# A change to a kernel

A Trainium2 kernel in Tile for eight cores. Each change is traced through the code before it is run; then its result is given, and at the end why.

## The inputs

From the reference program:

~~~python
D_MODEL = 1024
BATCH = 1
SEQ = 512
DEPTH = 2
N_MEM = 256
N_A_LAYERS = DEPTH // 2
N_B_LAYERS = DEPTH - N_A_LAYERS
QBLOCK = 128
TOK_HEADS = 12
HEAD_DIM = 64
MEM_HEADS = 4
MEM_HEAD_DIM = 64
TOK_WIDTH = TOK_HEADS * HEAD_DIM
MEM_WIDTH = MEM_HEADS * MEM_HEAD_DIM
MIX_WIDTH = TOK_WIDTH + MEM_WIDTH
MLA_Q_RANK = 256
MLA_KV_RANK = 128
MLA_NOPE = 64
MLA_ROPE = 32
MLA_V = HEAD_DIM
ROPE_THETA = 10000.0
MLA_IN = MLA_Q_RANK + MLA_KV_RANK + MLA_ROPE + MEM_WIDTH
NSA_GROUPS = 2
NSA_HPG = TOK_HEADS // NSA_GROUPS
NSA_BRANCHES = 3
CMP_LEN = 32
CMP_STRIDE = 16
CMP_HIDDEN = 256
SEL_LEN = 64
SEL_TOPK = 16
WINDOW = 512
NSA_IN = TOK_WIDTH + TOK_HEADS * NSA_BRANCHES + MEM_WIDTH
NSA_KV = NSA_BRANCHES * 2 * NSA_GROUPS * HEAD_DIM
D_FF = 2816
DN_ALPHA = (2 * DEPTH) ** 0.25
DN_BETA = (8 * DEPTH) ** -0.25
LN_EPS = 1e-5
RMS_EPS = 1e-6
NEG = -1e30
FORCE_BONUS = 1e4
kernel_name = "yoco_mla_nsa_macaron_deepnorm_mem"
_drawn_inputs = setup_float32
def setup_float32(seed: int = 0) -> dict:
    key = jax.random.key(0)
    ks = jax.random.split(key, 20)
    def nrm(k, shape, fan_in, gain=1.0):
        return jax.random.normal(k, shape, jnp.float32) * (gain * fan_in ** -0.5)
    def gain(k, shape):
        return 1.0 + 0.02 * jax.random.normal(k, shape, jnp.float32)
    return {
        "x": jax.random.normal(ks[0], (BATCH, SEQ, D_MODEL), jnp.float32),
        "mem": jax.random.normal(ks[1], (BATCH, N_MEM, D_MODEL), jnp.float32),
        "ln_g": gain(ks[2], (DEPTH, 3, D_MODEL)),
        "ln_b": 0.02 * jax.random.normal(ks[3], (DEPTH, 3, D_MODEL), jnp.float32),
        "ffn_w_gu": nrm(ks[4], (DEPTH, 2, D_MODEL, 2 * D_FF), D_MODEL),
        "ffn_w_down": nrm(ks[5], (DEPTH, 2, D_FF, D_MODEL), D_FF, DN_BETA),
        "w_mem_kv": nrm(ks[6], (DEPTH, D_MODEL, 2 * MEM_WIDTH), D_MODEL),
        "w_out": nrm(ks[7], (DEPTH, MIX_WIDTH, D_MODEL), MIX_WIDTH, DN_BETA),
        "mla_w_in": nrm(ks[8], (N_A_LAYERS, D_MODEL, MLA_IN), D_MODEL),
        "mla_q_norm_g": gain(ks[9], (N_A_LAYERS, MLA_Q_RANK)),
        "mla_kv_norm_g": gain(ks[10], (N_A_LAYERS, MLA_KV_RANK)),
        "mla_w_uq": nrm(ks[11], (N_A_LAYERS, MLA_Q_RANK, TOK_HEADS * (MLA_NOPE + MLA_ROPE)), MLA_Q_RANK),
        "mla_w_ukv": nrm(ks[12], (N_A_LAYERS, MLA_KV_RANK, TOK_HEADS * (MLA_NOPE + MLA_V)), MLA_KV_RANK),
        "nsa_w_in": nrm(ks[13], (N_B_LAYERS, D_MODEL, NSA_IN), D_MODEL),
        "nsa_w_kv": nrm(ks[14], (D_MODEL, NSA_KV), D_MODEL),
        "cmp_pos": 0.1 * jax.random.normal(ks[15], (2, CMP_LEN, HEAD_DIM), jnp.float32),
        "cmp_w1": nrm(ks[16], (2, CMP_LEN * HEAD_DIM, CMP_HIDDEN), CMP_LEN * HEAD_DIM),
        "cmp_b1": 0.02 * jax.random.normal(ks[17], (2, CMP_HIDDEN), jnp.float32),
        "cmp_w2": nrm(ks[18], (2, CMP_HIDDEN, HEAD_DIM), CMP_HIDDEN),
    }
def setup_float32(seed=0):
    import zlib
    import numpy as np
    out = dict(_drawn_inputs(seed))
    spreads = {}
    factors = {'mla_q_norm_g': 8.0,
     'mla_kv_norm_g': 8.0,
     'cmp_pos': 5.886,
     'cmp_b1': 28.247,
     'mem': 3.036,
     'w_mem_kv': 2.87}
    for name, (base, spread) in spreads.items():
        noise = np.random.default_rng([zlib.crc32(name.encode()), seed]).standard_normal(out[name].shape)
        drawn = base * np.exp(spread * noise) if base else spread * noise
        out[name] = __import__('jax').numpy.asarray(drawn.astype(out[name].dtype))
    for name, factor in factors.items():
        out[name] = (out[name] * factor).astype(out[name].dtype)
    return out
def setup_inputs():
    return {k: jnp.asarray(v).astype(jnp.bfloat16) for k, v in setup_float32(0).items()}
~~~

## The kernel

This version passes the check below. Parts that the changes do not touch are left out, as marked.

~~~python
import math
from contextlib import contextmanager
import ml_dtypes
import numpy as np
from concourse import bass, mybir
from concourse.libnrt import (
    PhysicalAddress,
    get_dma_mask_from_physical,
    logical_to_physical_core_id,
)
BF = mybir.dt.bfloat16
FH = mybir.dt.float16
F32 = mybir.dt.float32
I32 = mybir.dt.int32
ACT = mybir.ActivationFunctionType
OP = mybir.AluOpType
AX = mybir.AxisListType
BF_NP = ml_dtypes.bfloat16
ALPHA = 4.0 ** 0.25
LN_EPS = 1e-5 / (ALPHA * ALPHA)
RMS_EPS = 1e-6
NEG = -1e30
AHEAD = 3
PREWARM = 32
LEAD = 10.0
FUSE = ('down',)
def input_shard_spec():
    return {
        "mla_w_uq": (None, None, ("core_b", "hbm")),
        "mla_w_ukv": (None, None, ("core_b", "hbm")),
        "ffn_w_down": (None, None, ("core_b", "hbm"), None),
    }
def alibi_slopes(n):
    def pow2(k):
        start = 2.0 ** (-8.0 / k)
        return [start ** (i + 1) for i in range(k)]
    c = 2 ** math.floor(math.log2(n))
    s = pow2(c) + pow2(2 * c)[0::2][: n - c]
    return np.asarray(s, np.float32)
def consts():
    q = np.arange(128)
    key = np.arange(256)
# ... lines 43 to 84 left out
def route(arm, xor, avoid=0):
    base = arm.logical - arm.logical % 8
    rank = arm.logical % 8
    dst = logical_to_physical_core_id(base + (rank ^ xor), arm.node_id_4 & 1, trn_type="TRN2")
    mask = get_dma_mask_from_physical(arm.pa.phys, dst) & ~avoid
    pa = PhysicalAddress.from_phys(dst)
    return rank, pa.rid, pa.pnc, mask
def low(mask, n):
    found = [e for e in range(16) if mask >> e & 1][:n]
    assert len(found) == n
    return sum(1 << e for e in found)
LINK = {1: 0.85, 2: 1.25, 4: 1.45}
NBANKS = 7
FILLS = 4
FILL_LIFE = 4.0
TICK = 3.0
ENTRY = 3800
def _shape_of(shape, pattern, sizes):
    def parse(side):
        out, group = [], None
        for tok in side.replace("(", " ( ").replace(")", " ) ").split():
            if tok == "(":
                group = []
            elif tok == ")":
                out.append(group)
                group = None
            elif group is None:
                out.append([tok])
            else:
                group.append(tok)
        return out
    lhs, rhs = (parse(x) for x in pattern.split("->"))
    dims = dict(sizes)
    for group, size in zip(lhs, shape):
        unknown = [n for n in group if n not in dims]
        known = math.prod(dims[n] for n in group if n in dims)
        if unknown:
            dims[unknown[0]] = size // known
    return tuple(math.prod(dims[n] for n in group) for group in rhs)
class T:
    def __init__(self, shape, dt, make, key=None, gen=0, bufs=1, psum=False, group=None):
        self.shape, self.dt, self.make = tuple(shape), dt, make
        self.key, self.gen, self.bufs, self.psum, self.group = key, gen, bufs, psum, group
        self.dead = False
        self.real, self.users, self.writes, self.reads = None, [], [], []
    def get(self):
        if self.real is None:
            self.real = self.make()
        return self.real
    def __getitem__(self, idx):
        return V(self, (), self.shape, None)[idx]
class V:
    def __init__(self, base, chain, shape, box):
        self.base, self.chain, self.shape, self.box = base, chain, shape, box
    def __getitem__(self, idx):
        idx = idx if isinstance(idx, tuple) else (idx,)
        idx = idx + (slice(None),) * (len(self.shape) - len(idx))
        shape, box = [], []
        for i, n in zip(idx, self.shape):
            if isinstance(i, slice):
                lo, hi, step = i.indices(n)
                shape.append(max(0, -(-(hi - lo) // step)))
                box.append((lo, hi))
            else:
                box.append((i, i + 1))
        return V(self.base, self.chain + (("i", idx),), tuple(shape), self.box or tuple(box))
    def rearrange(self, pattern, **sizes):
        return V(self.base, self.chain + (("r", pattern, sizes),), _shape_of(self.shape, pattern, sizes), self.box)
    def bcast(self, axis, n):
        return V(self.base, self.chain + (("b", axis, n),), self.shape[:axis] + (n,) + self.shape[axis:], self.box)
    def resolve(self):
        x = self.base.get()
        for c in self.chain:
            if c[0] == "b":
                x = x.unsqueeze(c[1])
                x = x.broadcast_to([c[2] if i == c[1] else k for i, k in enumerate(x.shape)])
                continue
            x = x[c[1]] if c[0] == "i" else x.rearrange(c[1], **c[2])
        return x
def _meet(a, b):
    return all(x[0] < y[1] and y[0] < x[1] for x, y in zip(a, b))
def _real(x):
    return x.resolve() if isinstance(x, V) else x
class Op:
    def __init__(self, ways, outs, ins, lat):
        self.ways = ways
        self.eng = next(iter(ways)) if len(ways) == 1 else None
        self.dur = min(d for _, d in ways.values())
        self.outs, self.ins, self.lat = outs, ins, lat
        self.preds, self.succs, self.news, self.prio = {}, [], [], 0.0
        self.fill, self.until, self.fills = 0, None, []
        self.cols = int(self.dur / PE_COL)
class Recorder:
    GAP = {"PE": 0.17, "DVE": 0.15, "ACT": 0.17, "POOL": 0.2, "SP": 0.1}
    def __init__(self):
        self.ops, self.gens, self.lead, self.open = [], {}, 0.0, None
        self.filler = None
    def tile(self, pool, shape, dt, name, tag=None, bufs=None, psum=None, group=None, key=None):
        tag = tag or name
        kw = {} if bufs is None or psum is not None else {"bufs": bufs}
        make = lambda: pool.tile(shape, dt, tag=psum or tag, name=name, **kw)
        hist = self.gens.setdefault((id(pool), key or tag), [])
        t = T(shape, dt, make, (id(pool), key or tag), len(hist), bufs or 1, psum is not None, group)
        hist.append(t)
        return t
    def add(self, eng, emit, outs, ins, dur, lat=0.0):
        return self.add_any({eng: (emit, dur)}, outs, ins, lat)
    @contextmanager
    def fuse(self, kind):
        if kind not in FUSE:
            yield
            return
        self.open = []
        yield
        parts, self.open = self.open, None
        [eng] = {next(iter(p[0])) for p in parts}
        emits = [p[0][eng][0] for p in parts]
        def emit():
            for e in emits:
                e()
        def union(views):
            boxes = {}
            for v in views:
                box = boxes.get(v.base, v.box)
                boxes[v.base] = tuple((min(a, c), max(b, d)) for (a, b), (c, d) in zip(box, v.box))
            return [V(t, (), t.shape, box) for t, box in boxes.items()]
        self.add(eng, emit, union([v for p in parts for v in p[1]]), union([v for p in parts for v in p[2]]), sum(p[0][eng][1] for p in parts))
    def add_any(self, ways, outs, ins, lat=0.0):
        if self.open is not None:
            return self.open.append((ways, outs, ins))
        op = Op(ways, outs, ins, lat)
        eng = op.eng
        op.lead = self.lead
        for v, write in [(v, True) for v in outs] + [(v, False) for v in ins]:
            t = v.base
            if not t.users:
                op.news.append(t)
                hist = self.gens.get(t.key)
                if hist and t.gen >= t.bufs:
                    for u in hist[t.gen - t.bufs].users:
                        self._dep(op, u)
            for u, box, w in t.writes + (t.reads if write or t.psum else []):
                if u is op:
                    continue
                if not write and not w and eng and u.eng == eng:
                    continue
                if _meet(box, v.box) or (t.psum and (not eng or u.eng != eng or (w and write))):
                    self._dep(op, u)
            (t.writes if write else t.reads).append((op, v.box, write))
            if not t.users or t.users[-1] is not op:
                t.users.append(op)
        self.ops.append(op)
        if self.filler and eng != "PE" and not lat:
            for v in outs:
                n = math.prod(v.shape[1:])
                if not v.base.psum and v.base.dt in (FH, BF) and v.shape[0] == 128 and n >= 128:
                    self._spawn(v)
        return op
    def _spawn(self, v):
        n = math.prod(v.shape[1:])
        if n > 512:
            return
        for _ in range(FILLS):
            op = Op({"PE": (lambda: self.filler(v, n), n * PE_COL)}, [], [], 0.0)
            op.fill, op.lead = n, 0.0
            op.src = v.base
            on = self.ops[-1] if not self.ops[-1].fill else self.ops[-1].producer
            op.producer = on
            op.preds[on] = None
            on.fills.append(op)
            self.ops.append(op)
    def _dep(self, op, on):
        if on is not op and on not in op.preds:
            op.preds[on] = None
            on.succs.append(op)
    def _gap(self, a, b):
        if a.eng == b.eng and a.eng in ("PE", "POOL"):
            return a.lat
        return a.lat + self.GAP.get(a.eng, 0.17)
    def schedule(self):
        for op in reversed(self.ops):
            op.prio = op.dur + max((self._gap(op, s) + s.prio for s in op.succs), default=0.0)
        left = {op: len(op.preds) for op in self.ops}
        at = {op: 0.0 for op in self.ops}
        users_left = {}
        for op in self.ops:
            for v in {id(v.base): v.base for v in list(op.outs) + list(op.ins)}.values():
                if v.psum:
                    users_left[v] = users_left.get(v, 0) + 1
        engines = {e: [] for e in ("PE", "DVE", "ACT", "POOL", "SP")}
        free = dict.fromkeys(engines, 0.0)
        sp_next = 0
        sp_ops = [op for op in self.ops if op.eng == "SP"]
        for op in self.ops:
            if not left[op] and op.eng != "SP":
                for e in op.ways:
                    engines[e].append(op)
        banks = [0.0] * NBANKS
        held, order = {}, []
        sends_done = 0.0
        gate = {}
        done, recent, self.filled = 0, [], 0
        while done < len(self.ops):
            best = None
            for e, cand in engines.items():
                if e == "SP":
                    cand = [sp_ops[sp_next]] if sp_next < len(sp_ops) and not left[sp_ops[sp_next]] else []
                choice = None
                for op in cand:
                    t = max(at[op], free[e])
                    if op.fill:
                        if op.until is None:
                            op.until = at[op] + FILL_LIFE
                    need = sum(1 for n in op.news if n.psum)
                    if need:
                        if len(banks) < need:
                            continue
                        t = max(t, sorted(banks)[need - 1])
                    if e == "POOL" and op.lat:
                        t = max(t, sends_done)
                    if len(op.ways) > 1:
                        mine = t + op.ways[e][1]
                        if any(max(at[op], free[o]) + w[1] < mine for o, w in op.ways.items() if o != e):
                            continue
                    k = (t + (op.dur if op.fill else 0.0), -op.prio - op.lead + (1e6 - op.until if op.fill else 0.0))
                    if choice is None or k < choice[0]:
                        choice = (k, op, e)
                if choice and (best is None or choice[0] < best[0]):
                    best = choice
            if best is None:
                raise RuntimeError("no op can be placed")
            (t, _), op, op.eng = best
            op.emit, op.dur = op.ways[op.eng]
            if op.eng == "PE" and not op.fill and gate.get(op, -1.0) > free["PE"] - 0.12:
                op.dur += 0.11
            done += 1
            if op.fill:
                t -= op.dur
                while recent and recent[0][0] < t - TICK:
                    recent.pop(0)
                alive = t < op.until and not op.src.dead
                if alive and sum(n for _, n in recent) >= ENTRY:
                    at[op] = t + 0.15
                    done -= 1
                    continue
                if not alive:
                    engines["PE"].remove(op)
                    continue
                self.filled += 1
            if op.eng == "PE":
                recent.append((t, op.cols))
            for n in op.news:
                if n.psum:
                    banks.remove(min(banks))
            end = t + op.dur
            free[op.eng] = end
            if op.eng == "POOL" and op.lat:
                sends_done = end + op.lat
            if op.eng == "SP":
                sp_next += 1
            else:
                for e in op.ways:
                    engines[e].remove(op)
            order.append((t, len(order), op))
            for base in {id(v.base): v.base for v in list(op.outs) + list(op.ins)}.values():
                if base.psum:
                    users_left[base] -= 1
                    held[base] = max(held.get(base, 0.0), end)
                    if not users_left[base]:
                        banks.append(held[base] + 0.2)
            for n in op.news:
                if n.gen >= n.bufs:
                    self.gens[n.key][n.gen - n.bufs].dead = True
            for s in op.succs + op.fills:
                left[s] -= 1
                at[s] = max(at[s], end + self._gap(op, s))
                if op.eng != "PE":
                    gate[s] = max(gate.get(s, 0.0), end + self._gap(op, s))
                if not left[s] and s.eng != "SP":
                    for e in s.ways:
                        engines[e].append(s)
        self.span, self._order = max(t + op.dur for t, _, op in order), order
        return [op for _, _, op in order]
class Engine:
    def __init__(self, rec, name, real):
        self._rec, self._name, self._real = rec, name, real
    def __getattr__(self, method):
        def call(*args, **kw):
            outs = [args[0]] + [kw[k] for k in ("accum_out",) if k in kw]
            ins = [a for a in list(args[1:]) + [v for k, v in kw.items() if k != "accum_out"] if isinstance(a, V)]
            def emit():
                return getattr(self._real, method)(*[_real(a) for a in args], **{k: _real(v) for k, v in kw.items()})
            op = self._rec.add(self._name, emit, outs, ins, self._cost(method, outs[0], ins, args, len(outs) - 1))
            if op is not None:
                op.cols = math.prod(outs[0].shape[1:]) * ins[0].shape[0] // 128 if ins else 0
            return op
        return call
    def _cost(self, method, out, ins, args, accum=0):
        n = math.prod(out.shape[1:])
        if self._name == "PE":
            return max(0.055, n * PE_COL)
        if ins and method in ("tensor_reduce", "bn_stats"):
            n = math.prod(ins[0].shape[1:])
        if self._name == "ACT":
            return 0.055 + n * 0.00083 + 0.09 * len(ins[1:]) + 0.09 * accum
        if self._name == "POOL":
            return 0.3
        slow = any(v.base.psum or v.base.dt == F32 for v in ins[:1]) or method in ("scalar_tensor_tensor", "bn_stats", "reciprocal", "tensor_reduce")
        return 0.07 + n * (0.00104 if slow else 0.00052) + 0.05 * sum(1 for v in ins[1:] if math.prod(v.shape[1:]) == 1)
class Either:
    def __init__(self, rec, dve, act):
        self._rec, self._dve, self._act = rec, dve, act
    def _add(self, out, ins, dve_calls, act_calls):
        ways = {}
        for name, eng, calls in (("DVE", self._dve, dve_calls), ("ACT", self._act, act_calls)):
            def emit(eng=eng, calls=calls):
                for method, args, kw in calls:
                    getattr(eng._real, method)(*[_real(a) for a in args], **{k: _real(v) for k, v in kw.items()})
            dur = 0.0
            for method, args, kw in calls:
                vs = [a for a in list(args[1:]) + list(kw.values()) if isinstance(a, V)]
                dur += eng._cost(method, args[0], vs, args)
            ways[name] = (emit, dur)
        self._rec.add_any(ways, [out], ins)
    def copy(self, dst, src):
        self._add(dst, [src], [("tensor_copy", (dst, src), {})], [("copy", (dst, src), {})])
    def affine(self, whole, src, parts):
        dve = [("tensor_scalar", (o, i, a, b, OP.mult, OP.add), {}) for o, i, a, b in parts]
        act = [("activation", (o, i, ACT.Identity), dict(bias=b, scale=a)) for o, i, a, b in parts]
        self._add(whole, [src] + [x for p in parts for x in p[2:]], dve, act)
PE_COL = 0.00056
def kernel(tc, ins, outs):
    nc = tc.nc
    out = outs[0]
    SP = nc.sync
    rec = Recorder()
    PE, DVE, AC, PL = (
        Engine(rec, n, e) for n, e in (("PE", nc.tensor), ("DVE", nc.vector), ("ACT", nc.scalar), ("POOL", nc.gpsimd))
    )
    ANY = Either(rec, DVE, AC)
    GROUPS = [list(range(8))]
    C = {k: nc.inline_tensor(v, name="cst_" + k) for k, v in consts().items()}
# ... lines 427 to 431 left out
    with ExitStack() as st:
        wp = st.enter_context(tc.sbuf_pool(name="wp", bufs=1))
        fw = st.enter_context(tc.sbuf_pool(name="fw", bufs=2))
        ap_ = st.enter_context(tc.sbuf_pool(name="act", bufs=2))
# ... lines 436 to 439 left out
        warm = fs.tile([128, 512], F32, name="warm")
        still = wp.tile([128, 128], BF, name="still")
        nc.vector.memset(still[:], 0.5)
        def filler(v, n):
            to = warm[:, 0:n]
            if len(v.shape) == 3:
                to = to.rearrange("p (a b) -> p a b", b=v.shape[2])
            nc.tensor.matmul(to, still[:], v.resolve(), start=True, stop=True, skip_group_check=True)
        for _ in range(PREWARM):
            nc.tensor.matmul(warm[:, 0:128], still[:], still[:], start=True, stop=True, skip_group_check=True)
        rec.filler = filler
        def bank(shape, nm, dt=F32, key="m", bufs=2):
            return rec.tile(ps, shape, dt, nm, bufs=bufs, psum="b", key=key)
        def wt(shape, nm, dt=BF):
            return rec.tile(wp, shape, dt, nm)
        def load(eng, dst, src, ahead=None):
            size = math.prod(dst.shape) * (4 if dst.base.dt == F32 else 2)
            def emit():
                d = eng.dma_start(out=dst.resolve(), in_=src).ins
                if ahead is not None:
                    if len(ahead) >= AHEAD:
                        tc.add_manual_dep(
                            d, ahead[-AHEAD],
                            mybir.DependencyInfo(mybir.DependencyClass.Sync, mybir.DependencyReason.DATA),
                            reason="bounded run-ahead of the weight loads",
                        )
                    ahead.append(d.name)
            on_sp = eng is SP
            rec.add("SP" if on_sp else "ACT", emit, [dst], [], max(0.62, size / 330e3) if on_sp else 0.05, 2.0)
        ident2 = wt([128, 2, 128], "ident2")
        load(nc.scalar, ident2[:], C["ident"][:, :, :])
        ident = ident2[:, 0, :]
        identh = wt([128, 128], "identh", FH)
        DVE.tensor_copy(identh[:], ident)
        identq = ident2[:, 1, :]
        xin = []
        for s in range(2):
            t = rec.tile(ap_, [128, 1024], BF, f"xin{s}", tag=f"yy{s}", bufs=1)
            load(SP, t[:], ins["x"][0, bass.ds(h * 128 + s * 256, 128), :])
            xin.append(t)
        queue = []
        def bulk(dst, src):
            load(SP, dst, src, queue)
        def load_ffn(l, f, split):
            wgu = rec.tile(fw, [128, 8, 1408], BF, f"wgu{l}{f}", tag="wgu", bufs=2)
            wd = rec.tile(fw, [128, 6, 1024], BF, f"wd{l}{f}", tag="wd", bufs=2)
# ... lines 486 to 503 left out
        W = {}
# ... lines 505 to 512 left out
        early = rec.tile(wp, [128, 8192], BF, "early", tag="early")
        mem = early[:, 0:2048].rearrange("p (a b) -> p a b", a=2)
        memT = early[:, 2048:4096].rearrange("p (a b) -> p a b", a=8)
        wm = early[:, 4096:6144].rearrange("p (a b) -> p a b", a=8)
        w_in0 = wt([128, 8, 480], "w_in0")
        src = ins["mla_w_in"][0].rearrange("(k p) n -> p k n", p=128)
        bulk(w_in0[:, :, 0:416], src[:, :, 0:416])
        bulk(w_in0[:, :, 416:480], src[:, :, bass.ds(r * 64 + 416, 64)])
        uq = wt([128, 2, 3, 128], "uq")
        for k in range(2):
# ... lines 523 to 536 left out
        def load_wout(l):
            t = wt([128, 2, 1024], f"wout{l}")
            bulk(t[:, 0, :], ins["w_out"][l, bass.ds(r * 192, 128), :])
            bulk(t[0:64, 1, :], ins["w_out"][l, bass.ds(r * 192 + 128, 64), :])
            bulk(t[64:128, 1, :], ins["w_out"][l, bass.ds(r * 64 + 768, 64), :])
            return t
        wout = [load_wout(0)]
        W[0, 1] = load_ffn(0, 1, False)
        nkv = wt([128, 8, 6, 64], "nkv")
        src = ins["nsa_w_kv"].rearrange("(k p) (b g c) -> p k b g c", p=128, g=2, c=64)
        for i, b in enumerate((0, 1, 2, 4, 3, 5)):
            bulk(nkv[:, :, i, :], src[:, :, b, bass.ds(g, 1), :].rearrange("p k g c -> p k (g c)"))
        w2 = wt([128, 2, 2, 64], "w2")
        bulk(w2[:], ins["cmp_w2"].rearrange("j (c p) n -> p j c n", p=128))
        w_in1 = wt([128, 8, 265], "w_in1")
        src = ins["nsa_w_in"][0].rearrange("(k p) n -> p k n", p=128)
        bulk(w_in1[:, :, 0:192], src[:, :, bass.ds(r * 192, 192)])
        bulk(w_in1[:, :, 192:256], src[:, :, bass.ds(r * 64 + 804, 64)])
        bulk(w_in1[:, :, 256:265], src[:, :, bass.ds(r * 9 + 768, 9)])
        cmask = wt([128, 2, 48], "cmask")
        bulk(cmask[:], C["cmask"][bass.ds(pid, 1), :, :, :].rearrange("a s p n -> p (a s) n"))
        valid = wt([128, 2], "valid", F32)
        bulk(valid[:], C["valid"][bass.ds(pid, 1), :, :].rearrange("a p n -> (a p) n"))
        QT1 = [wt([68, 3, 128], f"QT1{s}", FH) for s in range(2)]
        KS = [[wt([68, 256], f"KS{b}{s}", FH) for s in range(2)] for b in range(2)]
        for s in range(2):
            bulk(QT1[s][64:68, :, :], C["aug"][bass.ds(pid, 1), :, :, :].rearrange("a p i n -> (a p) i n"))
            for b in range(2):
                bulk(KS[b][s][64:68, :], C["kaug"][:, s, :])
        KC = wt([68, 48], "KC", FH)
        bulk(KC[64:68, :], C["caug"][:, :])
        wout.append(load_wout(1))
        identf = identh[:]
        KT = [wt([128, 3, 256], f"KT{s}", FH) for s in range(2)]
        V0 = [wt([128, 2, 3, 64], f"V0{s}", FH) for s in range(2)]
        Z = wt([128, 2, 512], "Z", FH)
        Vc = wt([48, 64], "Vc", FH)
        KmT = wt([128, 256], "KmT", FH)
        Vm = wt([128, 2, 128], "Vm", FH)
        prm = wt([128, 96], "prm", F32)
        prm2 = wt([128, 39], "prm2", F32)
        posT = wt([128, 32], "posT")
        RX = [[[rec.tile(cm, [128, 1024], FH, f"rx{s}{st_}{p}") for p in range(2)] for st_ in range(2)] for s in range(2)]
        G0 = [rec.tile(cm, [128, 2, 128], FH, f"G0{s}") for s in range(2)]
        G1 = [rec.tile(cm, [128, 2, 3, 128], FH, f"G1{s}") for s in range(2)]
        OB = [rec.tile(cm, [128, 1024], BF, f"ob{s}") for s in range(2)]
        MANUAL = {mybir.EngineType.PE, mybir.EngineType.DVE, mybir.EngineType.Activation, mybir.EngineType.Pool, mybir.EngineType.SP}
        landing = [t.get()[:] for t in [t for a in RX for b in a for t in b] + G0 + G1 + OB]
        cc = st.enter_context(
            tc.collective(replica_groups=GROUPS, shared_outs=landing, sems=56, alternate_barrier_sems=True)
        )
        sems = iter(cc.sems)
        def act(shape, nm, s, dt=FH, tag=None, bufs=1):
            tag = tag or nm
            return rec.tile(ap_, shape, dt, f"{nm}{s}", tag=f"{tag}{s}", bufs=bufs)
        def small(shape, nm, s, dt=F32):
            return rec.tile(sm, shape, dt, f"{nm}{s}", tag=f"{nm}{s}", bufs=2)
        mhalf = wt([128, 2], "mhalf", F32)
        PL.memset(mhalf[:], -0.5)
        PL.memset(KC[0:64, :], 0.0)
        PL.memset(Vc[:], 0.0)
        def rsqrt(dst, v, eps, n, s):
            ve = small([128, n], f"ve{n}", s)
            PL.tensor_scalar(ve[:], v, eps, None, OP.add)
            PL.tensor_tensor(dst, ve[:], mhalf[:, 0:n], OP.pow)
        def send(xor, pairs, n=16):
            def emit():
# ... lines 604 to 615 left out
                for sem, (src, dst) in zip(ss, real):
                    cc.wait_inc(sem, n, acquire=[dst])
            size = sum(math.prod(src.shape) * 2 for src, _ in pairs)
            rec.add("POOL", emit, [d for _, d in pairs], [x for x, _ in pairs], 0.3, LINK[xor] + size / 131072 * 0.15 * 32 / n)
        def gather(src, dst):
# ... lines 621 to 637 left out
        H = [slice(0, 512), slice(512, 1024)]
        xT = [None, None]
        for s in range(2):
            xT[s] = act([128, 8, 128], "xT", s)
            for half in range(2):
                pt = bank([128, 4, 128], "pt", BF)
                for k in range(4):
                    PE.transpose(pt[:, k, :], xin[s][:, half * 512 + k * 128 : half * 512 + (k + 1) * 128], ident)
                ANY.copy(xT[s][:, half * 4 : half * 4 + 4, :], pt[:])
        pp = bank([128, 2, 128], "pp", BF)
        PE.transpose(pp[:, 0, 0:96], rows[0:96, 0, :], ident2[0:96, 0, 0:96])
        PE.transpose(pp[:, 1, 0:39], rows[0:39, 1, :], ident2[0:39, 0, 0:39])
# ... lines 650 to 652 left out
        COLS = [(0, i, i * 128) for i in range(4)] + [(1, i, 768 + i * 128) for i in range(4)]
        COLS += [(2, 0, 512), (2, 1, 640), (2, 2, 1280)]
        KORD = (0, 4, 1, 5, 2, 6, 3, 7)
        def gu_banks(s):
            return [bank([128, 4, 128], f"P0{s}", key=f"P0{s}", bufs=1), bank([128, 4, 128], f"P1{s}", key=f"P1{s}", bufs=1), bank([128, 3, 128], f"P2{s}", key=f"P2{s}", bufs=1)]
        def mid01(s, P, hT):
            t = act([128, 4, 128], "th", s)
            a = act([128, 4, 128], "ta", s, BF)
            u = act([128, 4, 128], "tu", s, BF)
            AC.activation(t[:], P[0][:], ACT.Tanh, scale=0.5)
            DVE.scalar_tensor_tensor(a[:], t[:], 1.0, P[0][:], OP.add, OP.mult)
            AC.activation(u[:], P[1][:], ACT.Copy, scale=0.25 / ALPHA)
            DVE.tensor_tensor(hT[:, 0:4, :], a[:], u[:], OP.mult)
        def mid2(s, P, hT):
            c = 0.25 / ALPHA
            t = act([128, 2, 128], "th2", s)
            a = act([128, 2, 128], "ta2", s, BF)
            AC.activation(t[:], P[2][:, 0:2, :], ACT.Tanh, scale=0.5)
            DVE.scalar_tensor_tensor(a[:], t[:], 1.0, P[2][:, 0:2, :], OP.add, OP.mult)
            DVE.scalar_tensor_tensor(hT[:, 4, :], a[:, 0, :], c, P[2][:, 2, :], OP.mult, OP.mult)
            DVE.scalar_tensor_tensor(hT[0:64, 5, :], a[0:64, 1, :], c, P[2][64:128, 1, :], OP.mult, OP.mult)
        def residual(acc, s, half):
            for k in range(4):
                PE.matmul(acc[:, k * 128 : (k + 1) * 128], xT[s][:, half * 4 + k, :], identq, start=False, stop=False, skip_group_check=True)
# ... lines 677 to 690 left out
        def ffn(s, l, f):
            wgu, wd = W[l, f]
            P = gu_banks(s)
# ... lines 694 to 709 left out
        def store(q, s, t):
            src = t[:]
            rec.add("SP", lambda: SP.dma_start(out=out[0, bass.ds(q * 128 + s * 256, 128), :], in_=src.resolve()), [], [src], 0.6)
        def reduce_ln(s, accs, idx, last=False):
# ... lines 714 to 745 left out
            D = act([128, 128], "Dl", s)
# ... lines 747 to 764 left out
        def attend(s, po, jobs):
            st_ = {}
            def scores(j):
                S = bank([128, 512], f"S{s}", key=f"S{s}")
                jobs[j][0](S)
                st_[j] = S
            def soft(j):
                _, n, coef, *_ = jobs[j]
                S = st_[j]
# ... lines 774 to 780 left out
                D = act([128, 128], "D", s, bufs=2)
                DVE.tensor_scalar(D[:], identf, ri[:], coef, OP.mult, OP.mult)
                st_[j] = (Pt, D)
            def turn(j):
                _, n, _, _, vb, _, _ = jobs[j]
                Pt, D = st_[j]
                pt = bank([128, 4, 128], f"PT{s}", key=f"PT{s}", bufs=1)
                kp = min(128, n)
                for b in range(len(vb)):
                    PE.matmul(pt[0:kp, b, :], Pt[:, b * 128 : b * 128 + kp], D[:], start=True, stop=True, skip_group_check=True)
                PT = act([128, 4, 128], "PT", s, bufs=2)
                ANY.copy(PT[0:kp, 0 : len(vb), :], pt[0:kp, 0 : len(vb), :])
                st_[j] = PT
            def values(j):
                _, n, _, dst, vb, start, stop = jobs[j]
                kp = min(128, n)
                for b, v in enumerate(vb):
                    PE.matmul(dst, v, st_[j][0:kp, b, :], start=start and b == 0, stop=stop and b == len(vb) - 1, skip_group_check=True)
# ... lines 799 to 810 left out
        def out_proj(s, l, po):
            oT = act([128, 2, 128], "oT", s)
            ANY.copy(oT[:], po[:])
            accs = [bank([128, 512], f"acc{s}{half}", key=f"acc{s}{half}", bufs=1) for half in range(2)]
            for half in range(2):
                for c in range(2):
                    PE.matmul(accs[half][:], oT[:, c, :], wout[l][:, c, H[half]], start=c == 0, stop=c == 1, skip_group_check=True)
                    if c == 0:
                        residual(accs[half], s, half)
            return accs
        def mem_kv():
# ... lines 822 to 833 left out
            for m in range(2):
                for k in range(8):
                    PE.matmul(pv[:, m, :], memT[:, k, m * 128 : (m + 1) * 128], wm[:, k, 128:256], start=k == 0, stop=k == 7, skip_group_check=True)
            ANY.copy(Vm[:], pv[:])
        def mla(s):
            pa = bank([128, 256], f"pa{s}", key=f"m{s}")
            pb = bank([128, 224], f"pb{s}", key=f"m{s}")
            for k in range(8):
                PE.matmul(pb[:], xT[s][:, k, :], w_in0[:, k, 256:480], start=k == 0, stop=k == 7)
            for k in range(8):
                PE.matmul(pa[:], xT[s][:, k, :], w_in0[:, k, 0:256], start=k == 0, stop=k == 7)
            ss = small([128, 2], "ss", s)
            rst = small([128, 2], "rst", s)
            junk = act([128, 256], "junk", s)
            R = act([128, 4, 128], "R", s)
            AC.activation(junk[:, 0:128], pb[:, 0:128], ACT.Square, scale=128.0 ** -0.5, accum_out=ss[:, 1:2])
            AC.activation(junk[:], pa[:], ACT.Square, scale=256.0 ** -0.5, accum_out=ss[:, 0:1])
            AC.copy(R[:, 0:2, :], pa[:].rearrange("p (a b) -> p a b", b=128))
            rsqrt(rst[:], ss[:], RMS_EPS, 2, s)
            DVE.tensor_copy(R[:, 2, :], pb[:, 0:128])
# ... lines 854 to 861 left out
            DD = act([128, 2, 128], "DD", s)
            for i in (1, 0):
                DVE.tensor_scalar(DD[:, i, :], identf, rst[:, i : i + 1], None, OP.mult)
            pl = bank([128, 2, 128], f"pl{s}", key=f"m{s}")
            PE.matmul(pl[:, 0, :], R[:, 2, :], DD[:, 1, :], start=True, stop=True, skip_group_check=True)
            PE.matmul(pl[:, 1, :], R[:, 3, :], identf, start=True, stop=True, skip_group_check=True)
            L = act([128, 2, 128], "L", s)
            DVE.tensor_scalar(L[:, 0, :], pl[:, 0, :], prm2[:, 38:39], None, OP.mult)
            DVE.tensor_copy(L[:, 1, :], pl[:, 1, :])
            send(4, [(L[:], G0[s][:])], 8)
            pc = bank([128, 2, 128], f"pc{s}", key=f"m{s}")
            for c in range(2):
                PE.matmul(pc[:, c, :], R[:, c, :], DD[:, 0, :], start=True, stop=True, skip_group_check=True)
            cqT = act([128, 2, 128], "cqT", s)
            for c in range(2):
                AC.activation(cqT[:, c, :], pc[:, c, :], ACT.Copy, scale=prm2[:, 36 + c : 37 + c])
            po = bank([128, 2, 128], f"po{s}", key=f"po{s}", bufs=1)
            pq = bank([128, 3, 128], f"pq{s}", key=f"m{s}")
            for i in range(3):
                for c in range(2):
# ... lines 882 to 885 left out
            def keys_values(side, src):
                cs = slice(side * 128, side * 128 + 128)
                pk = bank([64, 3, 128], f"pk{s}", key=f"m{s}")
                for i in range(3):
                    PE.matmul(pk[:, i, :], ukv[:, i, 0:64], src[:, 0, :], start=True, stop=True, skip_group_check=True)
                ANY.copy(KT[s][0:64, :, cs], pk[:])
                pv = bank([128, 3, 64], f"pv{s}", key=f"m{s}")
                PE.matmul(pv[:], src[:, 0, :], ukv[:, :, 64:128], start=True, stop=True, skip_group_check=True)
                ANY.copy(V0[s][:, side, :, :], pv[:])
                for i in range(3):
                    ANY.copy(KT[s][64:128, i, cs], src[64:128, 1, :])
            keys_values(0, L)
            keys_values(1, G0[s])
            n = 256 * (s + 1)
            def mem_scores(S):
                PE.matmul(S[:, 0:256], L[0:64, 1, :], KmT[0:64, :], start=True, stop=True)
            def tok_scores(i):
                def emit(S):
                    PE.matmul(S[:, n - 256 : n], ident, mask[:, 0, :], start=True, stop=False, skip_group_check=True)
                    for t in range(s + 1):
                        PE.matmul(S[:, t * 256 : t * 256 + 256], qT[:, i, :], KT[t][:, i, :], start=False, stop=True, skip_group_check=True)
                return emit
# ... lines 908 to 910 left out
            for i in range(3):
                jobs.append((tok_scores(i), n, inv, dsts[i], [V0[t][:, q, i, :] for t in range(s + 1) for q in range(2)], True, True))
            attend(s, po, jobs)
            return (out_proj(s, 0, po))
        def nsa_kv(s):
            pe1 = bank([128, 3, 128], f"pe{s}", key=f"m{s}")
            for i in range(2):
                for k in range(8):
                    PE.matmul(pe1[:, i, :], nkv[:, k, 2 * i : 2 * i + 2, :], xT[s][:, k, :], start=k == 0, stop=k == 7, skip_group_check=True)
            for k in range(8):
                PE.matmul(pe1[:, 2, :], xT[s][:, k, :], nkv[:, k, 4:6, :], start=k == 0, stop=k == 7, skip_group_check=True)
            E = act([128, 3, 128], "E", s)
            ANY.copy(E[:], pe1[:])
            gather(E[:], G1[s][:])
        def nsa_kv_spread(s):
            G = G1[s]
            for b in range(2):
                ANY.copy(KS[b][s][0:64, :].rearrange("p (q n) -> p q n", q=2), G[b * 64 : b * 64 + 64, :, 1, :])
            o = s * 256
            for j in range(2):
                pr_ = slice(j * 64, j * 64 + 64)
                ANY.copy(Z[0:64, j, o : o + 256].rearrange("p (q n) -> p q n", q=2), G[pr_, :, 0, :])
                for q in range(2):
                    b0 = o + q * 128
                    lo = 1 if b0 == 0 else 0
                    ANY.copy(Z[64:128, j, b0 + lo - 1 : b0 + 127], G[pr_, q, 0, lo:128])
        cz = []
        def compress(s):
            w0, nw, at = ((0, 15, 0), (15, 16, 32))[s]
            if not cz:
                cz.append(rec.tile(wp, [128, 2, 1024], FH, "cz", tag="w_in0"))
            zp = cz[0][:, s, 0:512].rearrange("p (j c w) -> p j c w", j=2, c=16)
            xr = cz[0][0:nw, s, 512:1024]
            for j in range(2):
                zw = Z[:, j, :].rearrange("p (w l e) -> p w l e", l=8, e=2)
                for hi in range(2):
                    o = j * 16 + hi * 8
                    DVE.tensor_tensor(
                        zp[:, j, hi * 8 : hi * 8 + 8, 0:nw].rearrange("p l w -> p w l"), zw[:, hi + w0 : hi + w0 + nw, :, 0],
                        posT[:, o : o + 8].bcast(1, nw), OP.add,
                    )
            pw = bank([nw, 512], f"pw{s}", key=f"pw{s}")
            for j in range(2):
                for c in range(16):
                    PE.matmul(pw[:, j * 256 : j * 256 + 256], zp[:, j, c, 0:nw], w1[:, j, c, :], start=c == 0, stop=c == 15, skip_group_check=True)
            ANY.copy(xr, pw[:])
            ph = bank([128, 4, nw], f"ph{s}", key=f"pw{s}")
            for i in range(4):
                PE.matmul(ph[:, i, :], xr[:, i * 128 : (i + 1) * 128], identf[0:nw, 0:nw], start=True, stop=True, skip_group_check=True)
            x = rec.tile(ap_, [128, 4, nw], F32, f"gx{s}", bufs=1)
            for i in range(4):
                DVE.tensor_scalar(x[:, i, :], ph[:, i, :], prm2[:, 32 + i : 33 + i], None, OP.add)
            x2 = rec.tile(ap_, [128, 4, nw], F32, f"gx2{s}", bufs=1)
            DVE.tensor_tensor(x2[:], x[:], x[:], OP.mult)
            DVE.tensor_scalar(x2[:], x2[:], 0.044715, 1.0, OP.mult, OP.add)
            DVE.tensor_tensor(x2[:], x2[:], x[:], OP.mult)
            AC.activation(x2[:], x2[:], ACT.Tanh, scale=math.sqrt(2.0 / math.pi))
            DVE.tensor_scalar(x2[:], x2[:], 0.5, 0.5, OP.mult, OP.add)
            gl = rec.tile(ap_, [128, 4, nw], FH, f"gl{s}", bufs=1)
            DVE.tensor_tensor(gl[:], x2[:], x[:], OP.mult)
            pc = bank([64, 2, 64], f"pcm{s}", key=f"pw{s}")
            for hc in range(2):
                PE.matmul(pc[0:64, 0, 0:nw], w2[:, 0, hc, :], gl[:, hc, :], start=hc == 0, stop=hc == 1, skip_group_check=True)
            for hc in range(2):
                PE.matmul(pc[at : at + nw, 1, :], gl[:, 2 + hc, :], w2[:, 1, hc, :], start=hc == 0, stop=hc == 1, skip_group_check=True)
            DVE.tensor_copy(KC[0:64, at : at + nw], pc[0:64, 0, 0:nw])
            DVE.tensor_copy(Vc[at : at + nw, :], pc[at : at + nw, 1, :])
        def nsa(s):
            pq = bank([128, 2, 128], f"pqn{s}", key=f"m{s}")
            for m in range(2):
                for k in KORD:
                    PE.matmul(pq[:, m, :], w_in1[:, k, m * 128 : (m + 1) * 128], xT[s][:, k, :], start=k == 0, stop=k == 7, skip_group_check=True)
            pg = bank([128, 9], f"pg{s}", key=f"m{s}")
            for k in range(8):
                PE.matmul(pg[:], xT[s][:, k, :], w_in1[:, k, 256:265], start=k == 0, stop=k == 7)
            q = QT1[s]
            qm = act([128, 128], "qm", s)
            DVE.tensor_scalar(qm[64:128, :], pq[64:128, 1, :], 0.125, None, OP.mult)
# ... lines 989 to 994 left out
            DVE.tensor_scalar(co[:, :, 0], co[:, :, 0], valid[:, s : s + 1], None, OP.mult)
            po = bank([128, 2, 128], f"pon{s}", key=f"po{s}", bufs=1)
            n = 256 * (s + 1)
            def mem_scores(S):
                PE.matmul(S[:, 0:256], qm[64:128, :], KmT[64:128, :], start=True, stop=True)
            def tok_scores(i, b):
                def emit(S):
                    PE.matmul(S[:, n - 256 : n], ident, mask[:, 1, :], start=True, stop=False, skip_group_check=True)
                    for t in range(s + 1):
                        PE.matmul(S[:, t * 256 : t * 256 + 256], q[:, i, :], KS[b][t][:], start=False, stop=True, skip_group_check=True)
                return emit
            nc_ = (15, 48)[s]
            def cmp_scores(i):
                def emit(S):
                    PE.matmul(S[:, 0:nc_], ident, cmask[:, s, 0:nc_], start=True, stop=False, skip_group_check=True)
                    PE.matmul(S[:, 0:nc_], q[:, i, :], KC[:, 0:nc_], start=False, stop=True, skip_group_check=True)
                return emit
            dsts = [po[0:64, 0, :], po[64:128, 0, :], po[0:64, 1, :]]
            jobs = [(mem_scores, 256, 1.0 / ALPHA, po[64:128, 1, :], [Vm[:, m, 64:128] for m in range(2)], True, True)]
            for i in range(3):
                for b in range(2):
                    vb = [G1[t][:, x, 2, b * 64 : b * 64 + 64] for t in range(s + 1) for x in range(2)]
                    jobs.append((tok_scores(i, b), n, co[:, i, b + 1 : b + 2], dsts[i], vb, i == b == 0, False))
            for i in range(3):
                jobs.append((cmp_scores(i), nc_, co[:, i, 0:1], dsts[i], [Vc[0:nc_, :]], False, True))
            attend(s, po, jobs)
            return (out_proj(s, 1, po))
        wgu, wd0 = W[0, 0]
        PP = [gu_banks(s) for s in range(2)]
        for k0 in range(0, 8, 2):
            for s in range(2):
                rec.lead = LEAD * (1 - s)
                for b, i, c in COLS:
                    for k in (k0, k0 + 1):
                        PE.matmul(PP[s][b][:, i, :], wgu[:, k, c : c + 128], xT[s][:, k, :], start=k == 0 and i == 0, stop=k == 7, skip_group_check=True)
        def lead(s):
            rec.lead = LEAD * (1 - s)
            return s
# ... lines 1033 to 1040 left out
        rec.lead = 0.0
# ... lines 1042 to 1045 left out
        w1 = rec.tile(wp, [128, 2, 16, 256], BF, "w1", tag="early")
        src = ins["cmp_w1"].rearrange("j (c p) n -> p j c n", p=128)
        for j in range(2):
            for c in range(0, 16, 4):
                bulk(w1[:, j, c : c + 4, :], src[:, j, c : c + 4, :])
        for s in range(2):
            reduce_ln(lead(s), mla(s), 1)
# ... lines 1053 to 1065 left out
        rec.lead = 0.0
# ... lines 1067 to 1075 left out
~~~

## The check

Each version is built for the chip and then run in the instruction-level simulator with its race detector on. The run must end, and the outputs must be finite and agree with the reference within bounds. A version can fail by a data race, a semaphore race, a deadlock, NaN or inf, wrong values, a read of memory that it has not written, or a refusal by the build. The simulator fills memory that was never written with NaN and refuses most reads of bytes that still belong to an earlier tile. Tile gives a tile its slot at its first write; tiles of one tag take their slots in the order in which the code first writes them, while other ready work may be reordered; a deadlock over slots is found when the kernel is built. The race detector takes semaphore waits and drains, with what follows from them, as order. Queue order serves between TensorE's matmuls and transposes, except in the row-tile case below; on another engine it does not order a compute instruction's write after an earlier compute instruction's read, whatever the distance. It also counts as data races, when nothing orders them, two engines on one PSUM bank and 32-partition quadrant, reads included; two matmuls from different row tiles of one tiling mode into one bank and quadrant; and two Pool instructions in which different Q7 cores both read or both write the same 16 partitions, the cores being counted from each operand's start partition. A wait on an engine's compute instruction covers its earlier compute instructions. Most reads of SBUF or PSUM bytes last written under another tensor's name are refused, padding included.

## Change 1, to the kernel above

~~~diff
--- before.py
+++ after.py
@@ -174,6 +174,7 @@
         self.preds, self.succs, self.news, self.prio = {}, [], [], 0.0
         self.fill, self.until, self.fills = 0, None, []
         self.cols = int(self.dur / PE_COL)
+        self.conf = (128, 128)
 class Recorder:
     GAP = {"PE": 0.17, "DVE": 0.15, "ACT": 0.17, "POOL": 0.2, "SP": 0.1}
     def __init__(self):
@@ -282,7 +283,7 @@
         banks = [0.0] * NBANKS
         held, order = {}, []
         sends_done = 0.0
-        gate = {}
+        gate, conf = {}, None
         done, recent, self.filled = 0, [], 0
         while done < len(self.ops):
             best = None
@@ -315,7 +316,7 @@
                 raise RuntimeError("no op can be placed")
             (t, _), op, op.eng = best
             op.emit, op.dur = op.ways[op.eng]
-            if op.eng == "PE" and not op.fill and gate.get(op, -1.0) > free["PE"] - 0.12:
+            if op.eng == "PE" and not op.fill and op.conf and (gate.get(op, -1.0) > free["PE"] - 0.12 or op.conf != conf):
                 op.dur += 0.11
             done += 1
             if op.fill:
@@ -332,6 +333,7 @@
                     continue
                 self.filled += 1
             if op.eng == "PE":
+                conf = op.conf or conf
                 recent.append((t, op.cols))
             for n in op.news:
                 if n.psum:
@@ -377,6 +379,8 @@
             op = self._rec.add(self._name, emit, outs, ins, self._cost(method, outs[0], ins, args, len(outs) - 1))
             if op is not None:
                 op.cols = math.prod(outs[0].shape[1:]) * ins[0].shape[0] // 128 if ins else 0
+            if op is not None and method == "matmul":
+                op.conf = (ins[0].shape[0], math.prod(ins[0].shape[1:]))
             return op
         return call
     def _cost(self, method, out, ins, args, accum=0):
@@ -557,13 +561,15 @@
         bulk(cmask[:], C["cmask"][bass.ds(pid, 1), :, :, :].rearrange("a s p n -> p (a s) n"))
         valid = wt([128, 2], "valid", F32)
         bulk(valid[:], C["valid"][bass.ds(pid, 1), :, :].rearrange("a p n -> (a p) n"))
-        QT1 = [wt([68, 3, 128], f"QT1{s}", FH) for s in range(2)]
-        KS = [[wt([68, 256], f"KS{b}{s}", FH) for s in range(2)] for b in range(2)]
+        QT1 = [wt([128, 3, 128], f"QT1{s}", FH) for s in range(2)]
+        KS = [[wt([128, 256], f"KS{b}{s}", FH) for s in range(2)] for b in range(2)]
+        KC = wt([128, 48], "KC", FH)
+        for t in QT1 + KS[0] + KS[1] + [KC]:
+            PL.memset(t[64:128], 0.0)
         for s in range(2):
             bulk(QT1[s][64:68, :, :], C["aug"][bass.ds(pid, 1), :, :, :].rearrange("a p i n -> (a p) i n"))
             for b in range(2):
                 bulk(KS[b][s][64:68, :], C["kaug"][:, s, :])
-        KC = wt([68, 48], "KC", FH)
         bulk(KC[64:68, :], C["caug"][:, :])
         wout.append(load_wout(1))
         identf = identh[:]
@@ -938,9 +944,10 @@
         def compress(s):
             w0, nw, at = ((0, 15, 0), (15, 16, 32))[s]
             if not cz:
-                cz.append(rec.tile(wp, [128, 2, 1024], FH, "cz", tag="w_in0"))
+                cz.append(rec.tile(wp, [128, 2, 1152], FH, "cz", tag="w_in0"))
+                PL.memset(cz[0][:, :, 0:640], 0.0)
             zp = cz[0][:, s, 0:512].rearrange("p (j c w) -> p j c w", j=2, c=16)
-            xr = cz[0][0:nw, s, 512:1024]
+            xr = cz[0][0:nw, s, 640:1152]
             for j in range(2):
                 zw = Z[:, j, :].rearrange("p (w l e) -> p w l e", l=8, e=2)
                 for hi in range(2):
@@ -949,11 +956,11 @@
                         zp[:, j, hi * 8 : hi * 8 + 8, 0:nw].rearrange("p l w -> p w l"), zw[:, hi + w0 : hi + w0 + nw, :, 0],
                         posT[:, o : o + 8].bcast(1, nw), OP.add,
                     )
-            pw = bank([nw, 512], f"pw{s}", key=f"pw{s}")
+            pw = bank([128, 512], f"pw{s}", key=f"pw{s}")
             for j in range(2):
                 for c in range(16):
-                    PE.matmul(pw[:, j * 256 : j * 256 + 256], zp[:, j, c, 0:nw], w1[:, j, c, :], start=c == 0, stop=c == 15, skip_group_check=True)
-            ANY.copy(xr, pw[:])
+                    PE.matmul(pw[:, j * 256 : j * 256 + 256], cz[0][:, s, (j * 16 + c) * 16 : (j * 16 + c) * 16 + 128], w1[:, j, c, :], start=c == 0, stop=c == 15, skip_group_check=True)
+            ANY.copy(xr, pw[0:nw, :])
             ph = bank([128, 4, nw], f"ph{s}", key=f"pw{s}")
             for i in range(4):
                 PE.matmul(ph[:, i, :], xr[:, i * 128 : (i + 1) * 128], identf[0:nw, 0:nw], start=True, stop=True, skip_group_check=True)
~~~

### Trace

1. The diff, hunk by hunk.
 - `Op.__init__` gains `self.conf = (128, 128)`. `schedule` gains a local `conf`, which enters one cost test and is updated after a PE placement. `Engine.call` sets `op.conf` for matmuls. These touch only modelled durations.
 - `QT1`, `KS` and `KC` grow from 68 to 128 partitions. `KC` is declared earlier. Seven `PL.memset(t[64:128], 0.0)` calls are added ahead of the DMA loads of rows 64 to 67.
 - `cz` (tag `w_in0`) grows from 1024 to 1152 columns and gets a Pool memset of columns 0:640. `xr` moves to 640:1152.
 - `pw` becomes `[128, 512]`. Its stationary operand becomes 128 flat columns of `cz`, and the evacuation reads `pw[0:nw, :]`.

2. Could the `conf` lines raise or misorder? Inside `fuse`, `add_any` returns the result of `append`, None, and the new line tests `op is not None`. For `PE.matmul(out, lhsT, rhs)`, `ins[0]` is the stationary view, so the shapes exist. Fill ops are built directly and hold `(128, 128)`. Comparing `conf` against `None` does not raise; at most it costs 0.11 more. An op becomes a candidate only after its `left` count reaches zero, so any new order still respects every recorded dependency. PSUM tiles still need an entry in `banks`.

3. Are all 128 rows of the enlarged score operands defined? `q[:, i, :]` and `KS[b][t][:]` now contract 128 rows.
 - Rows 64:128 come from the memset and rows 64:68 are then overwritten by `bulk(QT1[s][64:68, :, :], ...)` and `bulk(KS[b][s][64:68, :], ...)`.
 - The boxes (64,128) and (64,68) meet, so `_dep` puts each load after its memset.
 - `KS` rows 0:64 come from `nsa_kv_spread`. The writes of `QT1` rows 0:64 lie in left-out lines; their need is unchanged.
 - `KC` rows 0:64 come from `PL.memset(KC[0:64, :], 0.0)` and `compress`.
 - Rows 68:128 contribute 0 times 0, so the scores keep their values.

4. Can the SP queue stall for ever behind those memsets? The seven tiles are generation 0 with no predecessors, so each memset is ready at time 0 on Pool and no send precedes it by dependency. SP waits on them and they wait on nothing, so there is no cycle.

5. Does `cz` fit and order correctly in the old `w_in0` slot? `w_in0` takes 8·480·2 = 7680 bytes per partition; `cz` takes 2·1152·2 = 4608. `cz` is generation 1 with `bufs` 1, so its first op, now the Pool memset, depends on every user of `w_in0`. The DVE writes of `zp` carry box (0,512) in slab `s` and meet the memset box (0,640), so they follow it.

6. Do the flat stationary slices stay inside written bytes? For j=0, c=0 the slice is 0:128. For j=0, c=15 it is 240:368. For j=1, c=15 it starts at 31·16 = 496 and ends at 624, below 640. Columns 512:624 hold memset zeros under the name `cz`. With nw=15, column 15 of each chunk is also zero. Output rows 0 to nw-1 equal the old product; higher rows are finite and unread. `xr` begins at 640, clear of every slice.

7. Is `pw` still one legal bank? It holds 512 fp32, or 2 KiB, on 128 partitions. The j=1 `start` clears written-bits for the whole bank, but the j=0 group has finished by then and its data stays. Each matmul contracts 128 rows at tile position 0, so no row tiling appears. The DVE or ACT read of `pw[0:nw, :]` has a PSUM dependency on those matmuls.

8. Are the new Pool memsets legal and ordered against their Pool neighbours? The operands are SBUF fp16 starting at partition 64, and Pool may write SBUF. The Trainium skill's GPSIMD Engine Reference states that consecutive Pool instructions are no barrier between Q7 cores, which begin the next instruction independently. The check counts cores from each operand's start partition:
 - For `PL.memset(t[64:128], 0.0)`, core 0 writes partitions 64-79 and core 3 writes 112-127.
 - For `PL.memset(mhalf[:], -0.5)`, on 128 partitions from 0, core 4 writes 64-79 and core 7 writes 112-127.
 So different cores write the same groups of 16 partitions.

9. What orders that pair? The memsets write different tiles, so `add_any` records no edge. Neither has a predecessor, so both stand ready on Pool at time 0; swapping them leaves the pair without a recorded edge. The printed Pool compute operations of the old kernel (`mhalf`, `KC[0:64, :]`, `Vc[:]`, the `rsqrt` pair) start at partition 0, where core k always matches partitions 16k. The 64-start is new.

10. Does the rule need common bytes? As worded, it names the same 16 partitions and includes two reads, which cannot conflict by value, so it reads as a conflict of location. If it were meant only for shared bytes, `KC` and `mhalf` share none, and the 64-start memsets would be harmless. The printed code does not settle this. The new `cz` memset starts at 0 and agrees with its neighbours.

11. Weighing. Values, bounds, space and dependencies close in steps 2 to 7. The one open place is the Pool pair of steps 8 and 9, for which `add_any` records no edge; if nothing else orders it, the stated rule reports it on every schedule. The forecast is a data race between a `t[64:128]` memset and a full-partition Pool memset, held with moderate confidence because of step 10.

Verdict before the run: it fails with a data race (chance of passing: 42 in 100).

### Result

The version passed the check.

## Why change 1 passed

A near version deadlocked:

~~~text
concourse.bass_interp.DeadlockException: Deadlock detected!
Tile w_in0_437 (needed by I-438, InstDMACopy from kernel.py::462) is waiting for a slot of tag 'w_in0' (without tag= or offset=, a tile's tag is its name) of pool 'wp' (bufs=1); all of that tag's slots are held by cz_193.
If the tiles on a line above must be live at the same time, raise bufs= for their tag or give some of them another tag.
Core 0, ins I-473, InstDMACopy from kernel.py::462 deadlocked waiting for instruction I-438, InstDMACopy from kernel.py::462 to start in instruction I-473
[cut]
~~~

From that version to this one:

~~~diff
--- before.py
+++ after.py
@@ -946,7 +946,7 @@
             if not cz:
                 cz.append(rec.tile(wp, [128, 2, 1152], FH, "cz", tag="w_in0"))
+                PL.memset(cz[0][:, :, 0:640], 0.0)
             zp = cz[0][:, s, 0:512].rearrange("p (j c w) -> p j c w", j=2, c=16)
             xr = cz[0][0:nw, s, 640:1152]
-            PL.memset(cz[0][:, s, 0:640], 0.0)
             for j in range(2):
                 zw = Z[:, j, :].rearrange("p (w l e) -> p w l e", l=8, e=2)
~~~

The place most easily broken is the slot of tag `w_in0`. `add_any` adds the edges to the previous generation's users only `if not t.users`, so only the first op recorded on `cz` waits for the readers of `w_in0`. That rule comes from the code. `_dep` between ops on the same SBUF tile then needs `_meet` boxes.

In the near version, `PL.memset(cz[0][:, s, 0:640], 0.0)` ran once per slab. The slab 0 memset was first and carried the edges. The slab 1 memset found `t.users` non-empty, its box met nothing, and it had no predecessor, so `schedule` could emit it at the start. Tile gives the slot at the first write, so `cz_193` took it before `w_in0_437`; the message says exactly this.

Here one memset of `cz[0][:, :, 0:640]` is the first op. Every `zp` write has box columns 0:512 and meets it in either slab. `xr`, at 640:1152, does not meet it, but its copy reads `pw`, whose matmuls read flat slices of `cz` within columns 0:624, and these meet the memset and the `zp` writes. So every access to `cz` follows the old users.

In the kernel before the change, slab 1 was first touched by adds that read `Z`, which exists only after the gathers of a later layer; that data order protected it.

The Pool memsets at start 64 write tiles that share no bytes with `mhalf`; what explains the absence of a report is not shown.

The trace in hindsight. The forecast of step 11 went wrong. Step 9 says the pair "stand ready on Pool at time 0" and step 11 makes that a race "on every schedule" if nothing else orders it. The core counts of step 8 are right (core 0 against core 4 on 64-79). Step 10 raised the reading that the rule is meant only for shared bytes, and step 11 set it aside. The skill page's hazard concerns bytes a different core wrote. Nothing printed orders the pair; whether some unseen wait orders it is not shown, and the chip is not run.

Step 5 named the right edge, from the first op on `cz` to the users of `w_in0`, and the meeting of `zp` with the memset. It did not ask why one memset must span both slabs, and it never traced `xr`, whose box misses the memset. The line `if not t.users` would have shown the risk. The remaining numbers recount correctly.

To carry over. When an early-ready op such as a memset is added to a tile that reuses another tile's slot in this recorder, check that every op on the new tile reaches, through meeting boxes or data, the first op that carries the edges to the old tile's users.
